# A change to a kernel

A Trainium2 kernel in raw Bass. Each change is traced through the code before it is run; then its result is given, and at the end why.

## The inputs

From the reference program:

~~~python
D_MODEL = 1024
BATCH = 1
SEQ = 512
DEPTH = 2
RMS_EPS = 1e-6
SSD_D_INNER = D_MODEL
SSD_HEAD_DIM = 64
SSD_HEADS = SSD_D_INNER // SSD_HEAD_DIM
SSD_GROUPS = 2
SSD_HEADS_PER_GROUP = SSD_HEADS // SSD_GROUPS
SSD_STATE = 128
SSD_CONV = 4
SSD_CONV_DIM = SSD_D_INNER + 2 * SSD_GROUPS * SSD_STATE
SSD_CHUNK = 128
SSD_NORM_EPS = 1e-5
RET_HEADS = 4
RET_QK_DIM = D_MODEL // 2
RET_V_DIM = D_MODEL
RET_QK_HEAD = RET_QK_DIM // RET_HEADS
RET_V_HEAD = RET_V_DIM // RET_HEADS
RET_CHUNK = 128
ROPE_BASE = 10000.0
IN_WIDTHS = (SSD_D_INNER, SSD_CONV_DIM, SSD_HEADS, RET_QK_DIM, RET_QK_DIM, RET_V_DIM, RET_V_DIM)
IN_PROJ_DIM = SSD_D_INNER + SSD_CONV_DIM + SSD_HEADS + 2 * RET_QK_DIM + 2 * RET_V_DIM
MIX_WIDTH = SSD_D_INNER + RET_V_DIM
RWKV_HEAD = 64
RWKV_HEADS = D_MODEL // RWKV_HEAD
RWKV_DECAY_LORA = 64
RWKV_A_LORA = 64
RWKV_GATE_LORA = 160
RWKV_LN_EPS = 64e-5
MOE_GROUPS = 4
MOE_EXPERTS_PER_GROUP = 4
MOE_EXPERTS = MOE_GROUPS * MOE_EXPERTS_PER_GROUP
~~~

The reference program's inputs, by name, type and shape:

~~~text
x: float32 [1, 512, 1024]
norm_mix_w: float32 [2, 1024]
norm_ffn_w: float32 [2, 1024]
norm_final_w: float32 [1024]
w_in_e: float32 [1, 1024, 5648]
ssd_conv_w: float32 [1, 4, 1536]
ssd_conv_b: float32 [1, 1536]
ssd_dt_bias: float32 [1, 16]
ssd_a_log: float32 [1, 16]
ssd_d: float32 [1, 16]
ssd_norm_w: float32 [1, 1024]
w_out_e: float32 [1, 2048, 1024]
rw_mu: float32 [1, 6, 1024]
rw_wr: float32 [1, 1024, 1024]
rw_wk: float32 [1, 1024, 1024]
rw_wv: float32 [1, 1024, 1024]
rw_wo: float32 [1, 1024, 1024]
rw_w0: float32 [1, 1024]
rw_w1: float32 [1, 1024, 64]
rw_w2: float32 [1, 64, 1024]
rw_a0: float32 [1, 1024]
rw_a1: float32 [1, 1024, 64]
rw_a2: float32 [1, 64, 1024]
rw_g1: float32 [1, 1024, 160]
rw_g2: float32 [1, 160, 1024]
rw_kk: float32 [1, 1024]
rw_ka: float32 [1, 1024]
rw_rk: float32 [1, 16, 64]
rw_lnx_w: float32 [1, 1024]
rw_lnx_b: float32 [1, 1024]
moe_wg: float32 [2, 1024, 4]
moe_bg: float32 [2, 4]
moe_we: float32 [2, 1024, 16]
moe_be: float32 [2, 16]
moe_w1: float32 [2, 16, 1024, 512]
moe_w3: float32 [2, 16, 1024, 512]
moe_w2: float32 [2, 16, 512, 1024]
~~~

## The kernel

This version passes the check below. Parts that the changes do not touch are left out, as marked.

~~~python
from collections import namedtuple
from contextlib import ExitStack
import concourse.bass as bass
import numpy as np
from concourse import mybir
ALU = mybir.AluOpType
ACT = mybir.ActivationFunctionType
F32 = mybir.dt.float32
I32 = mybir.dt.int32
U32 = mybir.dt.uint32
AX = mybir.AxisListType
P = 128
SEQ, D = 512, 1024
NT = SEQ // P
# ... lines 15 to 24 left out
W_HEADS, W_HD, W_LORA, G_LORA = 16, 64, 64, 160
# ... lines 26 to 28 left out
EXPERTS, FF = GROUPS * EPG, 512
STEPS = 3
SMALL, LARGE = 2 * P // 4, 3 * P // 4
# ... lines 32 to 58 left out
for _n, _w in (("mix0", KD), ("mix1", KD), ("ffn0", KD), ("ffn1", KD), ("conv", S_CONV * XBC_BLOCKS),
               ("convb", XBC_BLOCKS), ("ssdn", KD), ("mu", 6 * KD), ("w0", KD), ("a0", KD), ("kk", KD),
               ("ka", KD), ("rk", KD)):
# ... lines 62 to 67 left out
def shape_constants():
# ... lines 69 to 72 left out
    before = (i[:, None] < i[None, :])
    after = (i[:, None] > i[None, :])
# ... lines 75 to 78 left out
    head = np.where(np.arange(EXPERTS) == 0, SMALL, 0)
    more = np.tile((head[:, None, None] + np.array([SMALL, 0])[None, :, None] + LARGE * np.arange(LARGE_UNITS)[None, None, :]).reshape(1, -1), (P, 1))
# ... lines 81 to 85 left out
    common = np.concatenate([ident, upto, before, after, same_half, half_sel, visit, np.ones((P, P)), fold, slot_of, row_of, iota16, np.tile(head, (P, 1)), more, expert_step, row_half, -2 * visit - 1], 1).astype(f)
# ... lines 87 to 90 left out
    half = R_QK // 2
# ... lines 92 to 119 left out
        self.engine, self.sem, self.n = engine, sem, 0
# ... lines 121 to 129 left out
    def wait(self, n=None):
# ... lines 131 to 147 left out
def wide(ap, *shape):
    return ap.to_broadcast(list(shape))
# ... lines 150 to 245 left out
class Combine:
# ... lines 247 to 249 left out
    def __init__(self, t, layer, rows):
        self.t, self.rows = t, rows
        sem = lambda n: t.semaphore(f"combine{layer}_{n}")
# ... lines 253 to 261 left out
        at = NT * 4 * 96
# ... lines 263 to 308 left out
    def keep(self, dve, banks):
# ... lines 310 to 313 left out
    def last_parts(self, pe):
        t = self.t
        pe.wait_ge(self.s_kept, 4)
        for m in range(NT):
            cols = slice(m * P, (m + 1) * P)
            for s in range(4):
                for half in range(2):
                    rows, bank = slice(64 * half, 64 * half + 64), t.bank[self.PAIRS[m][half]]
# ... lines 322 to 325 left out
                    mm = t.nc.tensor.matmul(out, self.turned[rows, s, cols], y, start=s == 0, stop=s == 3)
# ... lines 327 to 340 left out
        for half in range(2):
# ... lines 342 to 362 left out
        self.rows = Combine(t, layer, rows)
# ... lines 364 to 366 left out
        for half in range(2):
# ... lines 368 to 389 left out
class FirstNorm:
# ... lines 391 to 417 left out
    def scalar(self, act):
        t, a, norm = self.t, self.a, self.norm
        act.dma_start(t.common[:, :], a["common"]).then_inc(t.s_const, 16)
        act.dma_start(t.cols[:, :], a["cols"]).then_inc(t.s_const, 16)
# ... lines 422 to 426 left out
    def vector(self, dve):
        t, norm = self.t, self.norm
        for i, eps in enumerate((RMS_EPS, 1e-5, LN_EPS)):
# ... lines 430 to 445 left out
def in_proj_phase(t, a, xn, xs, ut, s2, s3, s4, parts, xbc, xc, z, g, v, q, k, dt, bt, qr, kr, qt, kt, kd, tmp, a_dt, cum, ecum, ea):
# ... lines 447 to 449 left out
    early, late = slice(0, HALF // 2), slice(HALF // 2, SEQ)
# ... lines 451 to 453 left out
    steps = [("first", 0, None, 0), ("bands", 0, None, 0)] + [("x", 0, None, m) for m in range(NT)]
    for p in range(len(PAIRS)):
        for i, (prod, half) in enumerate((prod, half) for prod in PRODUCTS for half in range(2)):
# ... lines 457 to 461 left out
            if p == 1 and i == 5:
                steps.append(("B", p, None, 0))
            if p == 1 and i == 7:
                steps.append(("B", p, None, 1))
# ... lines 466 to 469 left out
    made = {s: i + 1 for i, s in enumerate(s for s in steps if s[0] != "cum")}
    copied = {s: i + 1 for i, s in enumerate(s for s in steps if s[0] not in ("first", "cum") and s[2] not in ("P2", "P3", "P7"))}
    summed = {s: i + 1 for i, s in enumerate(("sum", p, c, half) for p in range(len(PAIRS)) for c in ("11", "12", "22") for half in range(2))}
# ... lines 473 to 481 left out
        for part in ("11", "12", "22", "21"):
# ... lines 483 to 497 left out
    with ExitStack() as c:
# ... lines 499 to 546 left out
        def _(pe):
# ... lines 548 to 552 left out
            def before(p, prod, half):
                prior = p - 1
                if prod == "P1":
# ... lines 556 to 558 left out
                    if p == 2:
                        pe.wait_ge(s_ev, copied[("B", 1, None, 1)])
# ... lines 561 to 605 left out
            def four(bank, sources):
                for j, src in enumerate(sources):
# ... lines 608 to 610 left out
            for kind, p, prod, m in steps:
# ... lines 612 to 637 left out
                elif kind == "B":
# ... lines 639 to 657 left out
        def _(act):
# ... lines 659 to 668 left out
            for step in steps:
# ... lines 670 to 680 left out
                elif kind == "B":
# ... lines 682 to 737 left out
        def _(dve):
# ... lines 739 to 808 left out
            for h in range(R_HEADS):
                hs = slice(h * R_QK, (h + 1) * R_QK)
# ... lines 811 to 833 left out
def retention_phase(t, qt, kt, kd, v, g, s, state, yraw, y, a_dt, mov):
    nc = t.nc
    gamma = [1.0 - 2.0 ** (-5.0 - h) for h in range(R_HEADS)]
    with ExitStack() as c:
        s_qk = t.semaphore("ret_scores")
        s_msk = t.semaphore("ret_masked")
        s_y = t.semaphore("ret_y")
        s_up = t.semaphore("ret_update")
        s_st = t.semaphore("ret_state")
# ... lines 843 to 850 left out
        def _(pe):
            def scores(m):
                ms = slice(m * P, (m + 1) * P)
# ... lines 854 to 859 left out
            for m in range(NT):
                if m + 1 < NT:
                    scores(m + 1)
                    if m:
                        pe.wait_ge(s_st, R_HEADS * m)
# ... lines 865 to 871 left out
                if m:
                    pe.wait_ge(s_st, R_HEADS * m)
                for h in range(R_HEADS):
                    o = t.bank[2 + 2 * (m % 2) + h // 2][:, (h % 2) * R_V:(h % 2 + 1) * R_V]
                    mm = nc.tensor.matmul(o, s[:, m % 2, h, :], v[:, m, h * R_V:(h + 1) * R_V], start=True, stop=m == 0)
                    if m:
                        mm = nc.tensor.matmul(o, qt[:, h, m * P:(m + 1) * P], state[:, (m - 1) % 2, h, :], start=False, stop=True)
                mm.then_inc(s_y, 1)
        @block.scalar
        def _(act):
# ... lines 882 to 884 left out
            def scale(act, m):
                act.wait_ge(s_rs, m + 1)
                act.wait_ge(s_g, m + 1)
                for h in range(R_HEADS):
                    hs = slice(h * R_V, (h + 1) * R_V)
# ... lines 890 to 911 left out
        def _(dve):
            table = t.l0c[:, L0_RET:L0_RET + R_HEADS * P].rearrange("p (h n) -> p h n", h=R_HEADS)
            def squares(m):
                dve.wait_ge(s_raw, R_HEADS * (m + 1))
                for h in range(R_HEADS):
                    hs = slice(h * R_V, (h + 1) * R_V)
# ... lines 918 to 922 left out
            for m in range(NT):
# ... lines 924 to 928 left out
                if m + 1 < NT:
                    dve.wait_ge(s_up, m + 1)
                    if m:
                        dve.wait_ge(s_st, R_HEADS * m)
                    if m >= 2:
                        dve.wait_ge(s_y, m)
                    for h in range(R_HEADS):
                        up = t.bank[6 + h // 2][:, (h % 2) * R_V:(h % 2 + 1) * R_V]
                        if m:
                            ins = nc.vector.scalar_tensor_tensor(out=state[:, m % 2, h, :], in0=state[:, (m - 1) % 2, h, :],
                                                                 scalar=gamma[h] ** P, in1=up, op0=ALU.mult, op1=ALU.add)
                        else:
                            ins = nc.vector.tensor_copy(state[:, m % 2, h, :], up)
                        ins.then_inc(s_st, 1)
# ... lines 943 to 946 left out
class RetentionEnd:
# ... lines 948 to 951 left out
    def squares(self):
        nc, m = self.t.nc, NT - 1
        for h in range(R_HEADS):
            hs = slice(h * R_V, (h + 1) * R_V)
# ... lines 956 to 963 left out
        both = self.t.ret_ss[:, NT - 1, :]
        self.t.nc.scalar.activation(both, both, ACT.Sqrt, bias=self.t.eps[:, 0:1]).then_inc(self.s_root, 1)
    def inverse(self, dve):
        dve.wait_ge(self.s_root, 1)
        both = self.t.ret_ss[:, NT - 2:NT, :]
        self.t.nc.vector.reciprocal(both, both).then_inc(self.s_inv, 1)
    def scale(self, act):
        act.wait_ge(self.s_inv, 1)
        m = NT - 2
        for h in range(R_HEADS):
            hs = slice(h * R_V, (h + 1) * R_V)
            self.t.nc.scalar.activation(self.yr[:, m, hs], self.yr[:, m, hs], ACT.Copy, scale=self.t.ret_ss[:, m, h:h + 1]).then_inc(self.s_done, 1)
    def scale_last(self, dve):
# ... lines 977 to 979 left out
        for h in range(R_HEADS):
            hs = slice(h * R_V, (h + 1) * R_V)
            self.t.nc.vector.tensor_scalar(self.yr[:, m, hs], self.yr[:, m, hs], self.t.ret_ss[:, m, h:h + 1], None, ALU.mult).then_inc(self.s_done, 1)
class OutProjection:
    ORDER = [("P1", 0), ("P1", 1), ("P2", 0)] + [(prod, half) for prod in ("P5", "P3") for half in range(2)] + [("P2", 1)] + [
        (prod, half) for prod in ("P6", "P7", "P4") for half in range(2)]
# ... lines 986 to 989 left out
    def __init__(self, t, c, a, y, yr, mt, early_sums, late_sums, first):
        self.t, self.y, self.yr, self.mt, self.first = t, y, yr, mt, first
        self.w = a["w_out_e"][0].rearrange("(j k p) n -> j p k n", p=P, k=KD)
        sem = lambda n: t.semaphore(f"wout_{n}")
# ... lines 994 to 997 left out
        self.made = {(p, prod, half): i + 1 for i, (p, prod, half) in enumerate(
# ... lines 999 to 1008 left out
        early, late = slice(0, HALF // 2), slice(HALF // 2, SEQ)
        self.left = []
        for p, (s2, s3, s4) in enumerate((early_sums, late_sums)):
# ... lines 1012 to 1019 left out
        for part in ("11", "12", "22", "21"):
# ... lines 1021 to 1055 left out
        bank = {"P5": c_bank, "P3": c_bank, "P2": b_bank}.get(prod, a_bank)
        begins = prod in ("P1", "P5", "P2")
        part = self.right[prod]
# ... lines 1059 to 1079 left out
    def tensor(self, pe, waits):
        t, norm = self.t, self.norm
        pe.wait_ge(self.s_yr_ev, KD)
        for i, (prod, half) in enumerate(self.ORDER):
            self.product(pe, 0, prod, half, waits)
            if 5 <= i < 5 + KD:
                n = i - 5
                if n == 0:
                    pe.wait_ge(self.s_scaled, NT * S_GROUPS)
                    waits["state"](pe)
# ... lines 1090 to 1094 left out
        for prod, half in self.LAST:
# ... lines 1096 to 1155 left out
        bank = {"P5": c_bank, "P3": c_bank, "P2": b_bank}.get(prod, a_bank)
        i, j = (int(n) - 1 for n in self.GOES_TO[prod])
        dve.wait_ge(self.s_pe, self.made[(p, prod, half)])
        before = {"P2": (p, "P1", half), "P6": (p, "P3", half), "P7": (p, "P5", half)}.get(prod)
# ... lines 1160 to 1163 left out
        part = self.t.h[:, 2 * i + half, j * HALF:(j + 1) * HALF]
# ... lines 1165 to 1174 left out
        for prod, half in self.ORDER:
# ... lines 1176 to 1179 left out
        for prod, half in self.LAST:
# ... lines 1181 to 1194 left out
def ssd_phase(t, xc, xs, bt, z, dt, a_dt, mov, ecum, e, xdt, xde, state, decayed, y1, cbm, y, yr, g, ending):
    nc = t.nc
    steps = [(m, gr) for m in range(NT) for gr in range(S_GROUPS)]
    w = S_HPG * S_HD
    nh = NT * S_HEADS
    with ExitStack() as c:
# ... lines 1201 to 1209 left out
        s_y = t.semaphore("ssd_y")
# ... lines 1211 to 1225 left out
        def _(pe):
            def front(u):
# ... lines 1228 to 1237 left out
                ms = slice(m * P, (m + 1) * P)
# ... lines 1239 to 1241 left out
            for u, (m, gr) in enumerate(steps):
                ms = slice(m * P, (m + 1) * P)
# ... lines 1244 to 1257 left out
                if m:
                    pe.wait_ge(s_h, u - 1)
                    pe.wait_ge(s_t, u)
                    mm = nc.tensor.matmul(t.bank[3][:, :], xc[:, KD + S_GROUPS + gr, ms], state[:, gr, :], start=True, stop=True)
                mm.then_inc(s_y, 1)
            out.tensor(pe, {"y": lambda pe: pe.wait_ge(s_t, len(steps) - 1), "scores": lambda pe: pe.wait_ge(s_t, len(steps)),
                            "state": lambda pe: pe.wait_ge(s_h, len(steps) - S_GROUPS)})
        @block.scalar
        def _(act):
# ... lines 1267 to 1272 left out
            for u, (m, gr) in enumerate(steps):
# ... lines 1274 to 1293 left out
            for u, (m, gr) in enumerate(steps):
                if u % 2:
                    gs = slice(gr * w, (gr + 1) * w)
# ... lines 1297 to 1299 left out
        def _(pool):
            ch = Chain(pool, s_pool)
            for u, (m, gr) in enumerate(steps):
# ... lines 1303 to 1312 left out
                if 0 < m < NT - 1:
                    pool.wait_ge(s_h, u - 1)
                    nc.gpsimd.tensor_tensor(decayed[:, gr, :].rearrange("p (h d) -> p h d", h=S_HPG),
                                            state[:, gr, :].rearrange("p (h d) -> p h d", h=S_HPG),
# ... lines 1317 to 1321 left out
        def _(dve):
            ch = Chain(dve, s_dve)
            def tail(u):
                m, gr = steps[u]
                c0 = m * S_HEADS + gr * S_HPG
                gs = slice(gr * w, (gr + 1) * w)
# ... lines 1328 to 1332 left out
                if m + 1 < NT:
                    if m:
                        dve.wait_ge(s_dec, u - 1)
                        nc.vector.tensor_tensor(state[:, gr, :], decayed[:, gr, :], t.bank[7][:, :], ALU.add).then_inc(s_h, 1)
                    else:
                        nc.vector.tensor_copy(state[:, gr, :], t.bank[7][:, :]).then_inc(s_h, 1)
# ... lines 1339 to 1368 left out
            for u, (m, gr) in enumerate(steps):
                if u % 2 == 0:
                    gs = slice(gr * w, (gr + 1) * w)
# ... lines 1372 to 1386 left out
def moe(t, a, layer, first, ending):
# ... lines 1388 to 1400 left out
    ut, bank = A["ut"], t.bank
# ... lines 1402 to 1404 left out
    with ExitStack() as c:
        sem = lambda n: t.semaphore(f"moe{layer}_{n}")
# ... lines 1407 to 1417 left out
        s_half, s_y, s_ye, s_st = sem("w2_used"), sem("y"), sem("y_evacuated"), sem("y_stored")
# ... lines 1419 to 1456 left out
        after = ending(t, c)
# ... lines 1458 to 1462 left out
        before, ones = t.common[:, C_BEFORE:C_BEFORE + P], t.common[:, C_ONES:C_ONES + P]
# ... lines 1464 to 1471 left out
        def _(sp):
# ... lines 1473 to 1479 left out
            def visit(i, both):
# ... lines 1481 to 1498 left out
                for band in range(4):
                    sp.dma_start(large_rows[bass.ds(tail, BAND), band * QUARTER:(band + 1) * QUARTER],
                                 b["y2"][band * BAND:(band + 1) * BAND, :]).then_inc(s_st, 16)
# ... lines 1502 to 1639 left out
        def _(act):
# ... lines 1641 to 1646 left out
            act.sem_inc(s_st, STORES * 16)
            def visit(i):
# ... lines 1649 to 1657 left out
                act.wait_ge(s_st, STORES * 16 * i + STORES * 16)
# ... lines 1659 to 1663 left out
            with act.Fori(0, last) as i:
# ... lines 1665 to 1667 left out
                for half in range(2):
                    for e in range(2):
                        at = half * PAIR + e * BAND
                        where = small_rows[bass.ds(small, SMALL)] if e else large_rows[bass.ds(own, SMALL)]
                        act.dma_start(where[:, half * HALF:(half + 1) * HALF].rearrange("(s r) n -> r s n", r=BAND),
                                      b["y"][at:at + BAND, :, :]).then_inc(s_st, 16)
# ... lines 1674 to 1676 left out
        def _(dve):
# ... lines 1678 to 1786 left out
            def picked(pair):
                half, kk = divmod(2 * pair, KD // 2)
                dve.wait_ge(s_picked_x, pair + 1)
                nc.vector.tensor_tensor(b["xt"][:, kk:kk + 2, half, :], bank[FIRST[pair]][:, 0:2 * (LARGE + SMALL)].rearrange("p (k n) -> p k n", k=2),
                                        wide(w_col[:, 2 * pair:2 * pair + 2].unsqueeze(2), P, 2, LARGE + SMALL), ALU.mult).then_inc(s_xte, 1)
            picked(0)
            dve.wait_ge(s_meta, 3)
            second = [expert(dve, e, 1) for e in range(2)]
            for e in range(2):
                ch.add(nc.vector.tensor_scalar(inside[:, e, :], rank1[:, bass.ds(second[e], 1), :], begun[:, e, 1:2], None, ALU.add))
# ... lines 1797 to 1892 left out
            ending_rows.keep(dve, H)
            after.vector(dve)
        @block.gpsimd
        def _(pool):
# ... lines 1897 to 1924 left out
            pool.wait_ge(s_st, STORES * 16 * last + STORES * 16)
# ... lines 1926 to 1932 left out
def rwkv_phase(t, a, ut, xj, sg, lora, weights, sigma, ag, r, k, v, g, kkn, sq, root, tmp, keep, u, past, following):
# ... lines 1934 to 1943 left out
    low, top = slice(0, W_LORA), slice(W_LORA, P)
# ... lines 1945 to 1948 left out
    with ExitStack() as c:
        sem = lambda n: t.semaphore(f"rw_{n}")
# ... lines 1951 to 1955 left out
        s_d, s_p, s_k2, s_bon, s_out, s_pool, s_ends, s_rk = (sem(n) for n in (
            "decay_sums", "decay_exps", "decayed_by_dve", "bonus", "decayed_by_pool", "pool", "ends", "rk"))
        s_rp, s_rev, s_radd, s_rt, s_rs = (sem(n) for n in ("r_product", "r_evacuated", "r_added", "r_weight_sums", "r_token_sums"))
        early, late = slice(0, SEQ // 2), slice(SEQ // 2, SEQ)
# ... lines 1960 to 1962 left out
        part = {f"{i + 1}{j + 1}": t.ring[j][:, i * HK:(i + 1) * HK, :] for i in range(2) for j in range(2)}
        right = {"P1": "11", "P5": "12", "P3": "22", "P2": "21", "P6": "22", "P7": "11", "P4": "21"}
        order = [(prod, half) for prod in ("P1", "P2", "P5", "P3", "P6", "P7", "P4") for half in range(2)]
        made = {step: i + 1 for i, step in enumerate(order)}
        copied = {step: i + 1 for i, step in enumerate((prod, half) for prod in ("P1", "P5", "P6", "P4") for half in range(2))}
        summed = {step: i + 1 for i, step in enumerate((c_, half) for c_ in ("11", "12", "22") for half in range(2))}
# ... lines 1969 to 2000 left out
        before = Before(first=first, values=values_ready, gates=lambda engine, n: engine.wait_ge(s_ev, G2 + NT + n),
                        cleared=lambda engine: engine.wait_ge(s_cleared, 1),
                        keys=lambda engine: (engine.wait_ge(s_k2, 2 * KD), engine.wait_ge(s_bon, KD)), used=used)
# ... lines 2004 to 2026 left out
        def _(pe):
            def group(i, rows, pairs, between=None):
                if i >= BANKS:
                    pe.wait_ge(s_ev, i - BANKS + 1)
                for n, (left, right) in enumerate(pairs):
# ... lines 2032 to 2081 left out
            for b in range(KD):
                for j, rows in enumerate((low, top)):
# ... lines 2084 to 2152 left out
            def gate_rest(half):
                for m in range(NT):
                    rows = slice(m * GB, (m + 1) * GB)
# ... lines 2156 to 2159 left out
        def _(act):
# ... lines 2161 to 2169 left out
            def decays(b):
# ... lines 2171 to 2174 left out
                for m in range(NT):
                    at = slice(b * NT + m, b * NT + m + 1)
                    nc.scalar.activation(pinv[:, m, :], sigma[:, b, m * P:(m + 1) * P], ACT.Exp, bias=keep["up"][:, at], scale=-LOG_DECAY).then_inc(s_p, 1)
                for m in range(NT):
                    at = slice(b * NT + m, b * NT + m + 1)
                    nc.scalar.activation(pt[:, m, 1:], sigma[:, b, m * P:(m + 1) * P], ACT.Exp, bias=keep["down"][:, at], scale=LOG_DECAY).then_inc(s_p, 1)
                nc.scalar.activation(pt[:, :, 0:1], keep["mid"][:, b, :].unsqueeze(2), ACT.Exp, scale=-LOG_DECAY).then_inc(s_p, 1)
            act.wait_ge(s_one, 1)
            for first_mix, last_mix in ((0, 1), (1, 3)):
                for b in range(KD):
                    for which, x in starting[first_mix:last_mix]:
                        col = which * KD + b
                        nc.scalar.activation(x[:, b, :], ut[:, b, :], ACT.Copy, scale=keep["one_minus_mu"][:, col:col + 1]).then_inc(s_scaled, 1)
# ... lines 2188 to 2200 left out
            for b in range(KD):
                for j, (dst, bias) in enumerate(((sigma, "w0"), (ag, "a0"))):
# ... lines 2203 to 2205 left out
            for m in range(NT):
                band = slice(m * GB, (m + 1) * GB)
                ins = nc.scalar.activation(sg[band, 1, m * P:(m + 1) * P], t.bank[(G1 + 1) % BANKS][band, m * P:(m + 1) * P], ACT.Sigmoid)
            ins.then_inc(s_ev, 1)
            for b in range(KD):
                col = SHIFT_V * KD + b
                nc.scalar.activation(xj[1][:, b, :], ut[:, b, :], ACT.Copy, scale=keep["one_minus_mu"][:, col:col + 1]).then_inc(s_scaled, 1)
# ... lines 2213 to 2227 left out
            for name in ("mid", "end"):
                nc.scalar.activation(keep[name], keep[name], ACT.Exp, scale=LOG_DECAY).then_inc(s_ends, 1)
# ... lines 2230 to 2257 left out
        def _(dve):
            ch = Chain(dve, s_dve)
            one = keep["one_minus_mu"]
# ... lines 2261 to 2294 left out
            def sums():
# ... lines 2296 to 2302 left out
                ch.link(nc.vector.tensor_copy(keep["mid"].unsqueeze(3), by_chunk[:, :, :, MID:MID + 1]))
                flat = lambda ap: ap.rearrange("p b m -> p (b m)")
                nc.vector.tensor_tensor(keep["end"].unsqueeze(3), by_chunk[:, :, :, P - 1:P], keep["mid"].unsqueeze(3), ALU.subtract).then_inc(s_d, 1)
                nc.vector.tensor_scalar(keep["up"], flat(keep["mid"]), LOG_DECAY, None, ALU.mult).then_inc(s_d, 1)
                nc.vector.tensor_scalar(keep["down"], flat(keep["mid"]), -LOG_DECAY, None, ALU.mult).then_inc(s_d, 1)
# ... lines 2308 to 2326 left out
            def products(b):
# ... lines 2328 to 2334 left out
                nc.vector.scalar_tensor_tensor(out=x, in0=r[:, b, :], scalar=t.col("rk")[:, b:b + 1], in1=k2, op0=ALU.mult,
# ... lines 2336 to 2367 left out
            nc.vector.tensor_tensor(keep["factor"][:, :, 0:NT - 1], keep["end"][:, :, 0:NT - 1], keep["mid"][:, :, 1:NT], ALU.mult)
            dve.wait_ge(s_bon, KD)
            nc.vector.tensor_copy(keep["bonus"], t.bank[BONUS][:, 0:NT * W_HEADS]).then_inc(s_held, 1)
# ... lines 2371 to 2375 left out
            first.finish_inverse(0)
# ... lines 2377 to 2379 left out
        def _(pool):
# ... lines 2381 to 2405 left out
            for n, (c_, half) in enumerate(v_held):
# ... lines 2407 to 2416 left out
class Diagonal:
# ... lines 2418 to 2422 left out
    def product(self, sigma, ag, batch, banks, n):
        t = self.t
        m2, b = divmod(n, KD)
        for i in range(P // B32):
            cols = slice((2 * batch + m2) * P + i * B32, (2 * batch + m2) * P + (i + 1) * B32)
            for rr in range(2):
                rows = slice(64 * rr, 64 * rr + 64)
                mm = t.nc.tensor.matmul(t.bank[banks[rr]][i * B32:(i + 1) * B32, n * B32:(n + 1) * B32], sigma[rows, b, cols], ag[rows, b, cols],
# ... lines 2431 to 2435 left out
        for rr in range(2):
# ... lines 2437 to 2447 left out
        part = self.u["diag"][:, 0:n * w].rearrange("p (i c) -> p i c", i=n)
# ... lines 2449 to 2451 left out
    def finish_inverse(self, batch):
        nc, u = self.t.nc, self.u
        nc.vector.transpose(u["inv"][batch].rearrange("p (h c) -> p c h", c=B32), self.solved.rearrange("p i c -> p c i")).then_inc(self.s_solved, 1)
# ... lines 2455 to 2457 left out
class HeadNorm:
    def __init__(self, t, c, tag, y, v, g, lnw, lnb, sq, keep):
        self.t, self.y, self.v, self.g, self.lnw, self.lnb, self.sq, self.keep = t, y, v, g, lnw, lnb, sq, keep
        self.mean, self.var = keep["mean"], keep["var"]
# ... lines 2462 to 2467 left out
    def per_head(self, ap):
        return wide(ap.unsqueeze(2), P, W_HEADS, W_HD)
# ... lines 2470 to 2475 left out
    def centre(self, m):
        nc = self.t.nc
        self.ch.link(nc.vector.tensor_scalar(self.mean[:, m, :], self.mean[:, m, :], 1.0 / W_HD, None, ALU.mult))
# ... lines 2479 to 2482 left out
    def deviation(self, act, m):
        act.wait_ge(self.s_var, self.begun(m) + 1)
        self.t.nc.scalar.activation(self.var[:, m, :], self.var[:, m, :], ACT.Sqrt, bias=self.t.eps[:, 2:3], scale=1.0 / W_HD).then_inc(self.s_rt, 1)
# ... lines 2486 to 2511 left out
    def bonus_rows(self, pool, m):
        nc = self.t.nc
        pool.wait_ge(self.s_c, self.begun(m) + 1)
        bonus = self.keep["bonus"][:, m * W_HEADS:(m + 1) * W_HEADS]
        nc.gpsimd.tensor_tensor(self.heads(self.v[:, m, :]), self.heads(self.v[:, m, :]), self.per_head(bonus), ALU.mult).then_inc(self.s_bv, 1)
Engines = namedtuple("Engines", ("sync", "gpsimd", "tensor", "scalar", "vector"))
def rwkv_scan(t, c, a, sigma, ag, r, k, v, g, btok, ktok, u, state, keep, wo_ring, s_w, first, sums, projected):
    nc = t.nc
    steps = [(m, p) for m in range(NT) for p in range(2)]
    B = B32
    BLOCKS = P // B
    LOWER, UPPER, OUT, UPDATE, RHS = 3, 4, 1, 2, 0
    DIAG = (1, 2)
    ROWS = (5, 6) * 6 + (2, 7, 0, 7)
    TURNED = 12
    KINDS = (("ak", k, sigma, C_BEFORE), ("rb", ag, r, C_UPTO), ("rk", k, r, C_UPTO))
    AK, RB, RK = range(3)
    todo = [(src, dst, m, j) for src, dst in ((k, ktok), (ag, btok)) for m in range(NT) for j in range(2)]
    four = lambda ap: ap.rearrange("p (h n) -> p h n", h=4)
    eight = lambda ap: ap.rearrange("p (h n) -> p h n", h=8)
    head = lambda j, rr: slice((2 * j + rr) * W_HD, (2 * j + rr + 1) * W_HD)
# ... lines 2533 to 2538 stand in the diff
    normed = HeadNorm(t, c, "scan", btok, v, g, u["lnw"], u["lnb"], u["sq"], keep)
    s_ln = sem("norm_weights")
    s_rows, s_rows_e, s_zero, s_set, s_new = sem("rows_turned"), sem("rows_evacuated"), sem("zeroed"), sem("diagonal_set"), sem("state_added")
    s_lt, s_lt_e, s_x5, s_x5_e, s_m5, s_m5_e = (sem(n) for n in ("lower", "lower_evacuated", "x32", "x32_evacuated", "m32", "m32_evacuated"))
    s_early, s_early_e, s_below, s_below_e = (sem(n) for n in ("early_solved", "early_evacuated", "below_added", "below_evacuated"))
    s_sc, s_sc_e, s_rhs, s_rhs_e, s_sa, s_sa_e = (sem(n) for n in ("scores", "scores_masked", "rhs", "rhs_evacuated", "sa", "sa_evacuated"))
    s_up, s_up_e, s_y, s_y_e, s_st = (sem(n) for n in ("update", "update_added", "y", "y_evacuated", "state"))
    output = rwkv_output(t, c, btok, g, r, wo_ring, s_w, first, sums, normed, s_y_e, s_up_e)
    mask = lambda col: wide(t.common[:, col:col + P].unsqueeze(1), P, 4, P)
    tt, lt = [eight(x) for x in u["tt"]], eight(u["lt"])
    inv, inv_t = ([x.rearrange("p (h n) -> p h n", n=B) for x in u[n]] for n in ("inv", "inv_t"))
# ... lines 2550 to 2552 left out
    def inverses(table, it, rows):
        m, p = steps[it]
        at = (m % 2) * KD + 4 * p
        return u[table][m // 2][rows, :].rearrange("p (r h n) -> p r h n", r=2, n=B)[:, :, at:at + 4, :]
    def by_half(ap):
        return ap.rearrange("p (r h) n -> p r h n", r=2)
    def sync(sp):
        wo = a["rw_wo"][0].rearrange("(k p) n -> p k n", p=P)
        sp.wait_ge(s_m5, 4)
        sp.wait_ge(s_set, 4 * BLOCKS)
        for i, name in enumerate(("lnw", "lnb")):
# ... lines 2564 to 2582 left out
    def tensor(pe, gate_begin, gate_rest):
        def scores(it, kind):
            m, p = steps[it]
            ms = slice(m * P, (m + 1) * P)
# ... lines 2587 to 2595 left out
        def lower(it):
# ... lines 2597 to 2600 left out
            for j in range(4):
                for i in range(2):
                    for rr in range(2):
                        mm = nc.tensor.matmul(t.bank[LOWER + rr][half(i), j * 96:(j + 1) * 96], ag[half(rr), 4 * p + j, m * P + 64 * i:m * P + 64 * i + 64],
                                              sigma[half(rr), 4 * p + j, m * P + B:(m + 1) * P], start=True, stop=True)
            mm.then_inc(s_lt, 1)
        def x32(it):
            batch, heads = of_step(it)
            pe.wait_ge(s_lt_e, 2 * it + 2)
            pe.wait_ge((second if batch else projected.first).s_solved, 1)
            for rr, j, h, hc in heads:
                for i in (0, 2):
                    mm = nc.tensor.matmul(t.bank[LOWER][quarter(i + 1), h * B:(h + 1) * B], lt[quarter(i), h, i * B:(i + 1) * B],
                                          inv[batch][quarter(i), hc, :], start=True, stop=True)
            mm.then_inc(s_x5, 1)
        def m32(it):
            batch, heads = of_step(it)
            pe.wait_ge(s_x5_e, 2 * it + 2)
            pe.wait_ge((second if batch else projected.first).s_solved, 2)
            for rr, j, h, hc in heads:
                out = slice(h * B, (h + 1) * B)
                for i in (0, 2):
                    mm = nc.tensor.matmul(t.bank[UPPER][quarter(i), out], lt[quarter(i + 1), h, i * B:(i + 1) * B],
                                          inv_t[batch][quarter(i + 1), hc, :], start=True, stop=True)
            mm.then_inc(s_m5, 1)
        def right_side(it):
            m, p = steps[it]
            pe.wait_ge(s_sc_e, 6 * it + 2)
            if it:
                pe.wait_ge(s_sa_e, 2 * it)
            if m:
                pe.wait_ge(s_st, 2 * (it - 2) + 2)
            for j in range(4):
                b = 4 * p + j
# ... lines 2635 to 2642 stand in the diff
            pe.wait_ge(s_m5_e, 2 * it + 2)
            pe.wait_ge(s_set, BLOCKS * (it + 1))
            for j in range(4):
                for rr in range(2):
                    mm = nc.tensor.matmul(t.bank[UPPER][half(rr), head(j, rr)], tt[it % 2][half(0), rr * 4 + j, 0:64], u["rhs"][half(0), head(j, rr)],
                                          start=True, stop=True)
            mm.then_inc(s_early, 1)
        def below(it):
            pe.wait_ge(s_early_e, 2 * it + 2)
            for rr in range(2):
                for j in range(4):
                    mm = nc.tensor.matmul(t.bank[RHS][half(1), head(j, rr)], lt[half(0), rr * 4 + j, B:B + 64], u["sa"][half(0), head(j, rr)],
                                          start=False, stop=True, skip_group_check=True)
            mm.then_inc(s_below, 1)
        def late_solution(it):
            pe.wait_ge(s_below_e, it + 1)
            for j in range(4):
                for rr in range(2):
                    mm = nc.tensor.matmul(t.bank[RHS][half(1 - rr), head(j, rr)], tt[it % 2][half(1), rr * 4 + j, 64:P], u["rhs"][half(1), head(j, rr)],
                                          start=True, stop=True)
            mm.then_inc(s_sa, 1)
        def update_of_v(it):
            m, p = steps[it]
            if it:
                pe.wait_ge(s_up_e, it)
            for j in range(4):
                for rr in range(2):
                    of = head(4 * p + j, rr)
                    nc.tensor.matmul(t.bank[UPDATE][half(rr), head(j, rr)], ktok[:, m, of], v[:, m, of], start=j == 0, stop=False)
        def update_of_sa(it):
            m, p = steps[it]
            for j in range(4):
                for rr in range(2):
                    mm = nc.tensor.matmul(t.bank[UPDATE][half(rr), head(j, rr)], btok[:, m, head(4 * p + j, rr)], u["sa"][:, head(j, rr)], start=False,
                                          stop=j == 3)
            mm.then_inc(s_up, 1)
        def y_of_state(it):
            m, p = steps[it]
            if it:
                pe.wait_ge(s_y_e, it)
            for j in range(4):
                b = 4 * p + j
                nc.tensor.matmul(t.bank[OUT][:, pair(j)], r[:, b, m * P:(m + 1) * P], state[:, b, :], start=j == 0, stop=False)
        def y_of_v(it):
            m, p = steps[it]
            pe.wait_ge(s_sc_e, 6 * it + 6)
            if it and not m:
                pe.wait_ge(s_y_e, it)
# ... lines 2691 to 2703 stand in the diff
                second.product(sigma, ag, 1, DIAG, n)
        gate_begin(0, 0)
        pe.wait_ge(projected.first.s_evacuated, 2)
        rows(pe, 0, 2)
        gate_begin(0, 1)
        rows(pe, 2, 3)
        gate_begin(0, 2)
        rows(pe, 3, 5)
        gate_begin(0, 3)
        rows(pe, 5, 6)
        gate_rest(0)
# ... lines 2715 to 2738 left out
        for it, (m, p) in enumerate(steps):
# ... lines 2740 to 2754 left out
            if more:
                lower(it + 1)
                late_solution(it)
                if it == 0:
                    pe.wait_ge(second.s_evacuated, 2)
# ... lines 2760 to 2777 left out
    def scalar(act, keep_gates):
# ... lines 2779 to 2782 left out
        def x32_evacuation(it):
            act.wait_ge(s_x5, it + 1)
            act.wait_ge(s_lt_e, 2 * it + 2)
            for i in (0, 2):
                nc.scalar.activation(lt[quarter(i + 1), :, i * B:(i + 1) * B], eight(t.bank[LOWER][quarter(i + 1), 0:8 * B]), ACT.Copy).then_inc(s_x5_e, 1)
        def m32_evacuation(it):
            act.wait_ge(s_m5, it + 1)
            for i in (0, 2):
                nc.scalar.activation(tt[it % 2][quarter(i), :, (i + 1) * B:(i + 2) * B], eight(t.bank[UPPER][quarter(i), 0:8 * B]),
# ... lines 2792 to 2803 left out
        for it, (m, p) in enumerate(steps):
# ... lines 2805 to 2807 left out
            nc.scalar.activation(u["rhs"][half(0), :], t.bank[RHS][half(0), :], ACT.Copy).then_inc(s_rhs_e, 1)
            act.wait_ge(s_early, it + 1)
            for rr in range(2):
                nc.scalar.activation(of_heads(u["sa"][half(0), :], rr), of_heads(t.bank[UPPER][half(rr), :], rr), ACT.Copy).then_inc(s_early_e, 1)
            act.wait_ge(s_below, it + 1)
            nc.scalar.activation(u["rhs"][half(1), :], t.bank[RHS][half(1), :], ACT.Copy).then_inc(s_below_e, 1)
            if it == 0:
                act.wait_ge(projected.first.s_solved, 1)
                second.evacuate(act, DIAG)
            act.wait_ge(s_sa, it + 1)
            for rr in range(2):
                nc.scalar.activation(of_heads(u["sa"][half(1), :], rr), of_heads(t.bank[RHS][half(1 - rr), :], rr), ACT.Copy).then_inc(s_sa_e, 1)
# ... lines 2820 to 2827 left out
            nc.scalar.activation(btok[:, m, 4 * p * P:4 * (p + 1) * P], t.bank[OUT][:, :], ACT.Copy).then_inc(s_y_e, 1)
# ... lines 2829 to 2831 left out
    def vector(dve):
# ... lines 2833 to 2836 left out
            dve.wait_ge(s_sc, 3 * it + kind + 1)
            for rr in range(2):
                nc.vector.tensor_tensor(four(u[name][rr]), four(t.bank[5 + (f + rr) % 3][:, :]), mask(col), ALU.mult).then_inc(s_sc_e, 1)
        def new_state(it):
            m, p = steps[it]
            dve.wait_ge(s_up, it + 1)
            part = [(half(rr), slice(4 * p, 4 * p + 4), head(0, rr)) for rr in range(2)]
            for rows, bs, cols in part:
                new = four(t.bank[UPDATE][rows, :])[:, :, cols]
                if m:
                    ch.add(nc.vector.tensor_tensor(state[rows, bs, cols], state[rows, bs, cols], new, ALU.add))
                else:
# ... lines 2849 to 2857 stand in the diff
                second.eliminate(c0)
        n = normed
        early, middle, late = {}, {}, {}
        early[4], middle[4] = [(n.sums, 0), (n.centre, 0)], [(n.sums, 1), (n.centre, 1), (n.variance, 0)]
        early[5], middle[5], late[5] = [(n.variance, 1), (n.scale, 0)], [(n.weigh, 0), (n.shift, 0), (n.bonus, 0)], [(n.gate, 0), (n.scale, 1)]
        early[6], middle[6], late[6] = [(n.weigh, 1), (n.shift, 1)], [(n.sums, 2), (n.centre, 2), (n.bonus, 1)], [(n.gate, 1)]
        early[7], middle[7] = [(n.variance, 2)], [(n.scale, 2), (n.weigh, 2), (n.shift, 2), (n.bonus, 2), (n.gate, 2)]
        def normalise(parts):
            for part, m in parts:
                if part == n.sums:
                    dve.wait_ge(s_y_e, 2 * m + 2)
                if part == n.weigh:
                    dve.wait_ge(s_ln, 32)
                part(m)
        normed.start(dve)
        projected.values(dve)
        projected.cleared(dve)
        dve.wait_ge(projected.first.s_solved, 2)
# ... lines 2876 to 2903 stand in the diff
        projected.keys(pool)
        for x in u["tt"]:
# ... lines 2906 to 2923 stand in the diff
        normed.squares(pool, 2)
        output.gpsimd(pool)
    return Scan(sync, gpsimd, tensor, scalar, vector)
def rwkv_output(t, c, y, g, mt, ring, s_w, first, sums, normed, s_y_e, s_up_e):
    nc = t.nc
    LAST = NT - 1
    ORDER = (("P1", 0), ("P2", 0), ("P1", 1), ("P5", 0), ("P2", 1), ("P3", 0), ("P6", 0), ("P5", 1), ("P7", 0), ("P3", 1), ("P4", 0), ("P6", 1),
             ("P7", 1), ("P4", 1))
    GOES_TO = {"P1": (0, 0), "P2": (0, 0), "P3": (0, 1), "P6": (0, 1), "P5": (1, 1), "P7": (1, 1), "P4": (1, 0)}
    A_BANK, C_BANK, B_BANK, TURNED = (4, 7), (6, 3), 5, (0, 2, 3, 1)
    made = {step: i + 1 for i, step in enumerate(ORDER)}
    part = {f"{i + 1}{j + 1}": ring[j][:, i * HK:(i + 1) * HK, :] for i in range(2) for j in range(2)}
    right = {"P1": part["11"], "P2": part["21"], "P3": part["22"], "P5": part["12"], "P6": sums[0], "P7": sums[1], "P4": sums[2]}
    spare = g.rearrange("p m (h k n) -> p m h k n", h=2, k=HK)
    def left(half):
        low, high = mt[:, 0:HK, :], mt[:, HK:KD, :]
        even, odd = (slice((2 * half + i) * P, (2 * half + i + 1) * P) for i in range(2))
# ... lines 2941 to 2944 left out
    sem = lambda n: t.semaphore(f"out_{n}")
# ... lines 2946 to 2956 left out
    def tensor(pe):
        def transposes(m):
            pe.wait_ge(normed.s_y, m + 1)
            for i in range(2):
                n = 2 * m + i
                if n == 1:
                    pe.wait_ge(s_up_e, 2 * (NT - 1))
# ... lines 2964 to 2992 left out
        for prod, half in ORDER:
# ... lines 2994 to 3100 left out
def rwkv(t, a):
# ... lines 3102 to 3106 left out
    keep = {"one_minus_mu": t.l0c[:, 0:6 * KD], "mid": t.l0c[:, 64:64 + KD * NT].rearrange("p (b m) -> p b m", b=KD),
            "end": t.l0c[:, 128:128 + KD * NT].rearrange("p (b m) -> p b m", b=KD),
            "factor": t.l0c[:, 192:192 + KD * NT].rearrange("p (b m) -> p b m", b=KD), "bonus": t.l0c[:, 256:256 + NT * W_HEADS],
# ... lines 3110 to 3114 left out
    low = views(t, RING, [("tt0", (D,)), ("tt1", (D,)), ("t", (HALF,)), ("inv0", (D,)), ("sa", (HALF,))])
    high = views(t, at_kkn, [("diag", (D,)), ("turned", (D,)), ("solved", (D,)), ("inv_t0", (D,))]
                 + [(f"{n}{rr}", (HALF,)) for n in ("ak", "rb", "rk") for rr in range(2)] + [("lt", (8 * 96,))])
    u = {"tt": [low["tt0"], low["tt1"]], "t": low["t"], "sa": low["sa"], "rhs": t.l0c[:, HALF:2 * HALF], "lt": high["lt"],
         "diag": high["diag"], "turned": high["turned"], "solved": high["solved"],
         "inv": [low["inv0"], high["diag"]], "inv_t": [high["inv_t0"], high["turned"]]}
    u.update({n: [high[f"{n}{rr}"] for rr in range(2)] for n in ("ak", "rb", "rk")})
    past = t.past_semaphores()
    btok, ktok = (t.ring[i].rearrange("p k n -> p (k n)").rearrange("p (m n) -> p m n", m=NT) for i in range(2))
    state = t.zero.rearrange("p (b n) -> p b n", b=KD)
    after = {**u, "lnw": low["inv0"], "lnb": high["inv_t0"], "sq": high["solved"]}
# ... lines 3126 to 3130 left out
    rwkv_phase(t, a, M["ut"], [M["mix0"], M["mix1"]], M["sg"], M["lora"], weights, M["sigma"], M["ag"], M["r"], M["k"], V["v"], V["g"],
               M["kkn"], [M["lora"], M["sq"]], M["root"], T, keep, u, past,
               lambda c, projected: rwkv_scan(t, c, a, M["sigma"], M["ag"], M["r"], M["k"], V["v"], V["g"], btok, ktok, after, state, keep, wo_ring, s_w,
                                              first, [spare[n] for n in ("t2", "t3", "t4")], projected))
    return first
class CombinedFinal:
    def __init__(self, t, c, a, out, w, rows, y):
        sem = lambda n: t.semaphore(f"final_{n}")
# ... lines 3139 to 3141 left out
        self.rows = Combine(t, DEPTH - 1, rows)
# ... lines 3143 to 3168 left out
INPUTS = {"x": (1, SEQ, D), "w_in_e": None, "w_out_e": None, "cols": (P, N_COLS), "rows": (1, N_ROWS), "common": (P, C_ALL),
          "layer0": (P, L0_ALL)}
def views(t, start, spec):
    out, at = {}, start
# ... lines 3173 to 3188 left out
def trunk(nc, a, out):
    with ExitStack() as c:
# ... lines 3191 to 3193 left out
        t.cols, t.rows = sb("cols", [P, N_COLS]), sb("rows", [P, N_ROWS])
# ... lines 3195 to 3205 left out
        t.bank = [c.enter_context(nc.psum_tensor(f"bank{i}", [P, HALF], F32)) for i in range(8)]
        t.ident = t.common[:, C_IDENT:C_IDENT + P]
        t.col = lambda n: t.cols[:, COLS[n][0]:COLS[n][0] + COLS[n][1]]
# ... lines 3209 to 3211 left out
        t.s_rows = [c.enter_context(nc.semaphore(f"rows_stored{i}")) for i in range(DEPTH)]
# ... lines 3213 to 3220 left out
        at = RING
# ... lines 3222 to 3242 left out
        T2 = views(t, RING - 2 * R_HEADS * R_V, [("state", (2, R_HEADS, R_V))])
# ... lines 3244 to 3246 left out
        retention_phase(t, qt, kt, R["kd"], A["v"], A["g"], T["s"], T2["state"], yraw, yr, A["a_dt"], S3["mov"])
        S1 = views(t, at_q, [("e", (2, S_HPG, P)), ("xdt", (2, HALF)), ("xde", (2, HALF))])
        S2 = views(t, at_tmp, [("state", (S_GROUPS, HALF)), ("decayed", (S_GROUPS, HALF))])
# ... lines 3250 to 3258 left out
        ssd_phase(t, A["xc"], xs, A["bt"], A["z"], A["dt"], A["a_dt"], S3["mov"], A["ecum"], S1["e"], S1["xdt"], S1["xde"],
                  S2["state"], S2["decayed"], S3["y1"], S3["cbm"], ys, yr, A["g"], out_projection)
# ... lines 3261 to 3267 left out
def kernel(**inputs):
# ... lines 3269 to 3273 left out
    named = {"mix0": f["norm_mix_w"][0], "mix1": f["norm_mix_w"][1], "ffn0": f["norm_ffn_w"][0], "ffn1": f["norm_ffn_w"][1],
             "conv": f["ssd_conv_w"], "convb": f["ssd_conv_b"], "ssdn": f["ssd_norm_w"], "mu": f["rw_mu"], "w0": f["rw_w0"],
             "a0": f["rw_a0"], "kk": f["rw_kk"], "ka": f["rw_ka"], "rk": f["rw_rk"]}
    common, layer0 = shape_constants()
    mb = [np.concatenate([f["moe_bg"][i], f["moe_be"][i]]) for i in range(DEPTH)]
    arrays = {"x": f["x"], "w_in_e": f["w_in_e"], "w_out_e": f["w_out_e"],
              "cols": np.concatenate([blocks(named[n]) for n in COLS], 1),
# ... lines 3281 to 3293 left out
    second = np.concatenate([f["rw_w2"][0], f["rw_a2"][0]], 0)
    gate = np.concatenate([f["rw_g1"][0][:, :P]] + [f["rw_g1"][0][:, P:]] * (P // (G_LORA - P)), 1)
    arrays["rw_lora"] = np.stack([np.concatenate([per_block(first), second], 1), per_block(gate)])
# ... lines 3297 to 3308 left out
~~~

## The check

Each version is built for the chip and then run in the instruction-level simulator with its race detector on. The run must end, and the outputs must be finite and agree with the reference within bounds. A version can fail by a data race, a semaphore race, a deadlock, NaN or inf, wrong values, a read of memory that it has not written, or a refusal by the build. The simulator fills memory that was never written with NaN and refuses most reads of bytes that still belong to an earlier tile. The race detector takes semaphore waits and drains, with what follows from them, as order. Queue order serves between TensorE's matmuls and transposes, except in the row-tile case below; on another engine it does not order a compute instruction's write after an earlier compute instruction's read, whatever the distance. It also counts as data races, when nothing orders them, two engines on one PSUM bank and 32-partition quadrant, reads included; two matmuls from different row tiles of one tiling mode into one bank and quadrant; and two Pool instructions in which different Q7 cores both read or both write the same 16 partitions, the cores being counted from each operand's start partition. A wait on an engine's compute instruction covers its earlier compute instructions. Most reads of SBUF or PSUM bytes last written under another tensor's name are refused, padding included.

## Change 1, to the kernel above

~~~diff
--- before.py
+++ after.py
@@ -2533,6 +2533,7 @@
     pair = lambda b: slice(b * P, (b + 1) * P)
     half = lambda rr: slice(64 * rr, 64 * rr + 64)
     quarter = lambda i: slice(B * i, B * i + B)
+    tokens = lambda j, i: slice(j * P + 64 * i, j * P + 64 * i + 64)
     of_heads = lambda ap, rr: four(ap)[:, :, head(0, rr)]
     sem = lambda n: t.semaphore(f"scan_{n}")
     second = Diagonal(t, "scan", u)
@@ -2635,8 +2636,9 @@
                 if m:
                     nc.tensor.matmul(t.bank[RHS][:, pair(j)], sigma[:, b, m * P:(m + 1) * P], state[:, b, :], start=j == 0, stop=False)
                 for rr in range(2):
-                    mm = nc.tensor.matmul(t.bank[RHS][:, head(j, rr)], u["ak"][rr][:, pair(j)], v[:, m, head(b, rr)],
-                                          start=not m and j == rr == 0, stop=j == 3 and rr == 1)
+                    for i in range(2):
+                        mm = nc.tensor.matmul(t.bank[RHS][half(i), head(j, rr)], u["ak"][rr][:, tokens(j, i)], v[:, m, head(b, rr)],
+                                              start=not m and j == rr == 0, stop=j == 3 and rr == 1)
             mm.then_inc(s_rhs, 1)
         def early_solution(it):
             pe.wait_ge(s_rhs_e, it + 1)
@@ -2691,13 +2693,15 @@
             for j in range(4):
                 b = 4 * p + j
                 for rr in range(2):
-                    nc.tensor.matmul(t.bank[OUT][:, head(j, rr)], u["rk"][rr][:, pair(j)], v[:, m, head(b, rr)],
-                                     start=not m and j == rr == 0, stop=False)
+                    for i in range(2):
+                        nc.tensor.matmul(t.bank[OUT][half(i), head(j, rr)], u["rk"][rr][:, tokens(j, i)], v[:, m, head(b, rr)],
+                                         start=not m and j == rr == 0, stop=False)
         def y_of_sa(it):
             for j in range(4):
                 for rr in range(2):
-                    mm = nc.tensor.matmul(t.bank[OUT][:, head(j, rr)], u["rb"][rr][:, pair(j)], u["sa"][:, head(j, rr)], start=False,
-                                          stop=j == 3 and rr == 1)
+                    for i in range(2):
+                        mm = nc.tensor.matmul(t.bank[OUT][half(i), head(j, rr)], u["rb"][rr][:, tokens(j, i)], u["sa"][:, head(j, rr)], start=False,
+                                              stop=j == 3 and rr == 1)
             mm.then_inc(s_y, 1)
         def diagonal(first, end):
             for n in range(first, end):
@@ -2849,9 +2853,6 @@
                     ch.add(nc.vector.tensor_copy(state[rows, bs, cols], new))
             ch.wait()
             dve.sem_inc(s_up_e, 1)
-            for rows, bs, cols in part:
-                nc.vector.tensor_tensor(state[rows, bs, cols], state[rows, bs, cols], wide(keep["factor"][rows, bs, m:m + 1], 64, 4, W_HD),
-                                        ALU.mult).then_inc(s_st, 1)
         todo_c = iter(range(B - 1))
         def some(n):
             for _, c0 in zip(range(n), todo_c):
@@ -2876,28 +2877,21 @@
         masked(0, AK)
         for it, (m, p) in enumerate(steps):
             masked(it, RB)
-            if it in (1, 2):
-                some(3)
-            if it == 3:
-                second.finish_inverse(1)
+            some((0, 3, 2, B, 0, 0, 0, 0)[it])
             normalise(early.get(it, ()))
             masked(it, RK)
             if it == 0:
                 second.begin(dve)
-                some(3)
-            if it in (1, 2):
-                some(3 + 2 * it)
+            some((2, 4, 6, 0, 0, 0, 0, 0)[it])
             if it == 3:
+                second.finish_inverse(1)
                 second.finish_transposed(1)
             normalise(middle.get(it, ()))
             if it + 1 < len(steps):
                 masked(it + 1, AK)
             if m + 1 < NT:
                 new_state(it)
-            if it < 2:
-                some(4)
-            if it == 2:
-                some(B)
+            some((4, 3, 4, 0, 0, 0, 0, 0)[it])
             normalise(late.get(it, ()))
         output.vector(dve)
     def gpsimd(pool):
@@ -2906,18 +2900,32 @@
             nc.gpsimd.memset(x, 0.0).then_inc(s_zero, 1)
         pool.wait_ge(s_zero, 2)
         pool.wait_ge(projected.first.s_solved, 2)
-        for it, (m, p) in enumerate(steps):
-            if m >= 2:
+        def inverses_set(it):
+            if steps[it][0] >= 2:
                 pool.wait_ge(second.s_solved, 2)
             if it >= 2:
                 pool.wait_ge(s_sa, it - 1)
+                pool.wait_ge(s_st, 2 * min(it - 1, 2 * NT - 2))
             for i in range(BLOCKS):
                 nc.gpsimd.tensor_copy(by_half(tt[it % 2][quarter(i), :, i * B:(i + 1) * B]), inverses("inv_t", it, quarter(i))).then_inc(s_set, 1)
-            if it == 5:
-                pool.wait_ge(s_set, BLOCKS * (it + 1))
+        def state_decayed(it):
+            m, p = steps[it]
+            pool.wait_ge(s_up_e, it + 1)
+            pool.wait_ge(s_set, BLOCKS * (it + 2))
+            for rr in range(2):
+                part = state[half(rr), 4 * p:4 * p + 4, head(0, rr)]
+                nc.gpsimd.tensor_tensor(part, part, wide(keep["factor"][half(rr), 4 * p:4 * p + 4, m:m + 1], 64, 4, W_HD), ALU.mult).then_inc(s_st, 1)
+        inverses_set(0)
+        for it, (m, p) in enumerate(steps):
+            if it + 1 < len(steps):
+                inverses_set(it + 1)
+            if it == 4:
+                pool.wait_ge(s_set, BLOCKS * (it + 2))
                 normed.squares(pool, 0)
                 normed.squares(pool, 1)
                 pool.wait_ge(normed.s_bv, 2)
+            if m + 1 < NT:
+                state_decayed(it)
         pool.wait_ge(s_sa, len(steps) - 2)
         nc.clear_and_free_semaphores(projected.used)
         pool.wait_ge(s_set, BLOCKS * len(steps))
~~~

### Trace

**Step 1. The hunks.**
- New lambda `tokens(j, i)`, columns `j*128+64*i` to `+64`.
- `right_side`: each `ak` matmul becomes two, writing bank 0 partitions `half(i)`.
- `y_of_v` and `y_of_sa`: the same split into bank 1 (`OUT`).
- `new_state`: the DVE multiply by `keep["factor"]` and its `s_st` increments are removed.
- `vector`: the `some(...)` counts are redistributed, and `finish_inverse(1)` moves after `masked(3, RK)`.
- `gpsimd`: `inverses_set` runs one step ahead, the new `state_decayed` increments `s_st`, and the squares move from it 5 to it 4.

**Step 2. Shapes of the split matmuls.** The last slice is `tokens(3,1)` = 448:512, inside the 512 columns. The stationary operand is [128, 64], the moving operand is [128, 64], and the output is [64, 64] starting at partition 0 or 64. Both starts are legal column tile positions. The contraction is over all 128 rows in both halves, so there is one row tile and two column tiles. Row-tile collisions do not arise between them, and queue order serves.

**Step 3. Does the start flag still clear everything?** The Trainium skill's PSUM page says a starting matmul clears the bits of the bank only on the quadrants it writes.
- At m = 0, `start=not m and j == rr == 0` is true for both i = 0 (quadrants 0, 1) and i = 1 (quadrants 2, 3). Nothing is left stale from `late_solution(0)` when it = 1 begins.
- At m ≥ 1 the state matmul with `start=j == 0` covers 128 partitions, and every half matmul has start False.
- In `y_of_v` at m = 0 the same two starts occur, and `y_of_sa` never starts.

Each head is a separate column range, so a head's first write overwrites and later ones add. `below` then adds into `half(1)`, where the bits were set by the i = 1 matmuls. The sums are the old ones.

**Step 4. Stop flags.** At j = 3, rr = 1 the i = 0 matmul stops, and then i = 1 writes the other half with start False. Could a check treat the group as closed? `update_of_sa` stops `half(0)` at j = 3 and then writes `half(1)` of the same bank, so tracking by partitions is already relied on. At m ≥ 1 the group was opened over all 128 partitions, and each half gets its own stop. A small doubt remains about the bookkeeping of the stop flags.

**Step 5. `s_st` counts.** `state_decayed(it)` runs for `m + 1 < NT`, i.e. it 0..5, with two increments each: 2, 4, ..., 12. `right_side(it)` waits `2 * (it - 2) + 2`: it = 2 needs 2 (decay 0), it = 4 needs 6 (decay 2), it = 7 needs 12 (decay 5). Each is exactly the decay of the same heads one chunk earlier.

**Step 6. Is DVE's next read of the state ordered after Pool's write?** `new_state(it)` at m ≥ 1 has no `s_st` wait. It waits `s_up >= it + 1`, raised by `update_of_sa(it)`. That can finish only after the `sa` chain begun by `right_side(it)`, whose `s_st` wait covers `state_decayed(it-2)`. For it = 2, the chain is Pool decay 0, PE wait at 2, `s_up` 3, DVE add. This closes by transitivity.

**Step 7. Pool's own reads.** `state_decayed(it)` waits `s_up_e >= it + 1`, and `dve.sem_inc(s_up_e, 1)` follows `ch.wait()`, so the DVE writes are complete. `keep["factor"]` was written by DVE earlier, so the same wait covers it. Only columns m = 0..2 are read, which are those written by `[:, :, 0:NT - 1]`. All operands are in SBUF and start at partition 0 or 64 together, which is legal for Pool. PE's state reads stand before the update that allowed `new_state`, if `y_of_state(it)` precedes `update_of_sa(it)`; its call lies in left-out lines and the diff does not move it.

**Step 8. Q7 core overlap.** Cores count from the start partition. `inverses_set` uses starts 0, 32, 64, 96 with cores 0 and 1. `state_decayed` uses starts 0 and 64 with cores 0..3, so partitions 32..47 belong to core 2 in one and core 0 in the other.
- Copies before a decay: `wait_ge(s_set, BLOCKS * (it + 2))`. At it = 0 it is 8, reached by sets 0 and 1. At it = 5 it is 28, sets 0..6.
- Decay before copies: `s_st >= 2 * min(it - 1, 6)`. Set 2 waits 2, set 5 waits 8, set 7 waits 12. Every earlier decay is covered.
- Squares at it = 4 use full partitions: `s_set` 24 covers sets 0..5, and set 5's wait at 8 covers decay 3. `s_bv` 2 stands before decay 4, the fence that formerly stood before the copies of set 6.
- The final squares follow `s_set` 32, and set 7 already waited for 12.

Both directions are closed.

**Step 9. Does Pool's new order deadlock?** In trip it, set it+1 needs `s_sa >= it`, which is `late_solution(it-1)`, and `s_st` 2*it, already issued. Set 4 in trip 3 needs `second.s_solved` 2, which DVE gives in its it 3. PE there needs decay 1 and set 3, both issued before set 4. In trip 4 the squares need `centre` 0 and 1 from DVE's it 4, hence `s_y_e` 4. PE at it 4 and 5 needs decays 2 and 3, both before the squares. On PE, decay 4 is wanted first by `right_side(6)`. No cycle appears.

**Step 10. Earlier squares.** `sq` is the `solved` buffer. Set 4 has already waited for `second.s_solved` 2. `bonus_rows` rewrites `v` for m = 0, 1. The previous position stood behind `s_sa >= 4`, and set 5 makes the same wait now. Coverage is not weaker.

**Step 11. Elimination counts.** `B - 1` is 31. The trips give 2+4 = 6, then 3+4+3 = 10 (16), then 2+6+4 = 12 (28), and `some(B)` at it 3 takes the last 3. `zip(range(n), todo_c)` stops on the range first and loses no column. All 31 precede `finish_inverse(1)`, and none precedes `second.begin`.

**Step 12. The moved `finish_inverse(1)`.** PE's `x32(4)` waits `s_solved` 1, now raised after `masked(3, RK)`. If `x32(4)` stood before `scores(3, RK)` on PE, this would hang; that call order is in left-out lines. `m32(4)` already waited for a transposed copy made after `masked(3, RK)`. `finish_transposed` now follows directly, and its body is left out. If it reads `solved`, as its twin does, adjacency is harmless.

**Step 13. Weighing.** No fault is found in the printed lines. The riskiest new access is Pool's in-place write of `state`, closed toward DVE and PE by `right_side`'s `s_st` wait and toward Pool's copies by the `s_set` and `s_st` waits. The residual risks are the unseen `x32` placement and the adjacent finishing transposes. The forecast is a pass.

Verdict before the run: it passes the check (chance of passing: 79 in 100).

### Result

The version passed the check. It also gave the right result on a Trainium2 chip.

## Why change 1 passed

A near version failed with a data race:

~~~text
RaceCondition: Serialization hazard (Pool instruction with Q7 core 0 reading SBUF partitions 32-47 then Pool instruction with Q7 core 2 reading SBUF partitions 32-47): the earlier instruction is Pool instruction #144 and engine Pool is only synchronized with Pool instructions through #142 when the current instruction issues; two Q7 cores both reading, or both writing, the same 16 SBUF partitions at the same time can corrupt data and hang the Pool engine (seen on trn2 hardware). Make the Pool engine wait for the earlier instruction's completion before it issues the current one.
Earlier instruction:
[cut]
~~~

From that version to this one:

~~~diff
--- before.py
+++ after.py
@@ -2906,4 +2906,5 @@
             if it >= 2:
                 pool.wait_ge(s_sa, it - 1)
+                pool.wait_ge(s_st, 2 * min(it - 1, 2 * NT - 2))
             for i in range(BLOCKS):
                 nc.gpsimd.tensor_copy(by_half(tt[it % 2][quarter(i), :, i * B:(i + 1) * B]), inverses("inv_t", it, quarter(i))).then_inc(s_set, 1)
@@ -2911,4 +2912,5 @@
             m, p = steps[it]
             pool.wait_ge(s_up_e, it + 1)
+            pool.wait_ge(s_set, BLOCKS * (it + 2))
             for rr in range(2):
                 part = state[half(rr), 4 * p:4 * p + 4, head(0, rr)]
@@ -2918,6 +2920,4 @@
             if it + 1 < len(steps):
                 inverses_set(it + 1)
-            if m + 1 < NT:
-                state_decayed(it)
             if it == 4:
                 pool.wait_ge(s_set, BLOCKS * (it + 2))
@@ -2925,4 +2925,6 @@
                 normed.squares(pool, 1)
                 pool.wait_ge(normed.s_bv, 2)
+            if m + 1 < NT:
+                state_decayed(it)
         pool.wait_ge(s_sa, len(steps) - 2)
         nc.clear_and_free_semaphores(projected.used)
~~~

The easiest place to break was the step from Pool's inverse copies to Pool's state decay, now on one queue. By the settled rule, and by the message, Q7 cores count from the operand's start partition. A copy on `quarter(1)` starts at 32, so core 0 handles partitions 32-47. The decay on `half(0)` starts at 0, so core 2 handles them. Queue order does not hold one core behind another.

In the near version `state_decayed` waited only for `s_up_e`. At it = 0 that chain covers `early_solution(0)`'s wait for `s_set` 4, hence set 0, but not set 1, issued just before. The message fits: core 0 then core 2 reading 32-47, Pool synchronized through #142, earlier instruction #144. The pair is likely the `quarter(1)` copy of set 1 and decay 0.

`pool.wait_ge(s_set, BLOCKS * (it + 2))` is 8 there, both sets, and closes it. The other way, `pool.wait_ge(s_st, 2 * min(it - 1, 2 * NT - 2))` holds set n until decays 0..n-2 are done. With the decay below the squares, set 5's `s_st` wait at 8 covers decay 3 before the squares, and `s_bv` 2 stands before decay 4. The message shows only the first hazard; the one the other way, decay before copies, follows from the same rule, alone not run.

The trace in hindsight. Step 8 decided it: it named partitions 32..47, core 2 against core 0, and the waits at 8, 28 and 24 that separate copies, decays and squares. Recounted, these hold, as do the 12 decay increments and the 28 + 3 elimination columns. The pass settles step 4's doubt about the stop flags, step 12's doubt about where `x32(4)` stands, and the deadlock question of step 9, for this program. Steps 7 and 12 leaned on left-out lines: the order of `y_of_state` before `update_of_sa`, and the body of `finish_transposed`. The chip run gave right values as well.

To carry over. When Pool work with 64-partition operands is put among Pool copies that start at 32-partition quarters, count the Q7 cores from each start partition and check for a completion wait in both directions, including toward any full-partition Pool work nearby.
